# A change to a kernel

A Trainium2 kernel in raw Bass. Each change is traced through the code before it is run; then its result is given, and at the end why.

## The inputs

From the reference program:

~~~python
D_MODEL = 1024
BATCH = 1
SEQ = 512
DEPTH = 2
DEC_BATCH = 1
DEC_SEQ = 64
PAST_LEN = 1024
CHUNK = 64
N_MIXERS = 2
N_A = (DEPTH + 1) // 2
N_B = DEPTH // 2
SGU_CHUNK = 128
D_SGU = 2 * D_MODEL
SGU_GROUP_DIM = 128
SGU_GROUPS = D_SGU // SGU_GROUP_DIM
N_HEADS = 16
Q_LORA = 384
KV_LORA = 256
NOPE_DIM = 64
ROPE_DIM = 32
V_DIM = 64
QK_DIM = NOPE_DIM + ROPE_DIM
ATTN_SCALE = 1.0 / math.sqrt(QK_DIM)
ROPE_BASE = 10000.0
Q_BLOCK = 128
D_FF = 4 * D_MODEL
EPS = 1e-6
NEG_INF = -1e30
kernel_name = 'streaming_sgu_mla_hybrid_step'
_drawn_inputs = setup_inputs
def setup_inputs(seed: int = 0) -> dict:
    key = jax.random.key(seed)
    ks = jax.random.split(key, 24)
    def nrm(k, shape, scale):
        return jax.random.normal(k, shape, jnp.float32) * scale
    def gain(k, shape):
        return 1.0 + 0.1 * jax.random.normal(k, shape, jnp.float32)
    return {
        'x_prompt': nrm(ks[0], (BATCH, SEQ, D_MODEL), 1.0),
        'x_sample': nrm(ks[1], (DEC_BATCH, DEC_SEQ, D_MODEL), 1.0),
        'cache_kv_latent': nrm(ks[2], (N_B, DEC_BATCH, PAST_LEN, KV_LORA), 1.0),
        'cache_k_rope': nrm(ks[3], (N_B, DEC_BATCH, PAST_LEN, ROPE_DIM), 1.0),
        'mix_norm_g': gain(ks[4], (DEPTH, D_MODEL)),
        'mlp_norm_g': gain(ks[5], (DEPTH, D_MODEL)),
        'sgu_w_in': nrm(ks[6], (N_A, D_MODEL, 2 * D_SGU), D_MODEL ** -0.5),
        'sgu_norm_g': gain(ks[7], (N_A, D_SGU)),
        'sgu_w_s': nrm(ks[8], (N_A, SGU_GROUPS, SGU_CHUNK, SGU_CHUNK), 0.5 * SGU_CHUNK ** -0.5),
        'sgu_b_s': gain(ks[9], (N_A, SGU_GROUPS, SGU_CHUNK)),
        'sgu_w_out': nrm(ks[10], (N_A, D_SGU, D_MODEL), D_SGU ** -0.5),
        'mla_w_in': nrm(ks[11], (N_B, D_MODEL, Q_LORA + KV_LORA + ROPE_DIM), D_MODEL ** -0.5),
        'mla_q_norm_g': gain(ks[12], (N_B, Q_LORA)),
        'mla_kv_norm_g': gain(ks[13], (N_B, KV_LORA)),
        'mla_w_uq': nrm(ks[14], (N_B, Q_LORA, N_HEADS * QK_DIM), Q_LORA ** -0.5),
        'mla_w_ukv': nrm(ks[15], (N_B, KV_LORA, N_HEADS * (NOPE_DIM + V_DIM)), KV_LORA ** -0.5),
        'mla_q_nope_g': gain(ks[16], (N_B, NOPE_DIM)),
        'mla_q_rope_g': gain(ks[17], (N_B, ROPE_DIM)),
        'mla_k_nope_g': gain(ks[18], (N_B, NOPE_DIM)),
        'mla_k_rope_g': gain(ks[19], (N_B, ROPE_DIM)),
        'mla_w_o': nrm(ks[20], (N_B, N_HEADS * V_DIM, D_MODEL), (N_HEADS * V_DIM) ** -0.5),
        'mlp_w_up': nrm(ks[21], (DEPTH, D_MODEL, D_FF), D_MODEL ** -0.5),
        'mlp_w_down': nrm(ks[22], (DEPTH, D_FF, D_MODEL), D_FF ** -0.5),
    }
def setup_inputs(seed=0):
    import zlib
    import numpy as np
    out = dict(_drawn_inputs(seed))
    spreads = {}
    factors = {'cache_k_rope': 3.539,
     'mla_q_norm_g': 8.0,
     'mla_q_nope_g': 8.0,
     'mla_q_rope_g': 8.0,
     'mla_k_nope_g': 8.0}
    for name, (base, spread) in spreads.items():
        noise = np.random.default_rng([zlib.crc32(name.encode()), seed]).standard_normal(out[name].shape)
        drawn = base * np.exp(spread * noise) if base else spread * noise
        out[name] = jnp.asarray(drawn.astype(out[name].dtype))
    for name, factor in factors.items():
        out[name] = (out[name] * factor).astype(out[name].dtype)
    return out
~~~

## The kernel

This version passes the check below. Parts that the changes do not touch are left out, as marked.

~~~python
from contextlib import ExitStack
import numpy as np
import concourse.bass as bass
from concourse import mybir
F32 = mybir.dt.float32
F32R = mybir.dt.float32r
ALU = mybir.AluOpType
ACT = mybir.ActivationFunctionType
AX_X = mybir.AxisListType.X
P = 128
D = 1024
KD = D // P
SEQ, DEC, PAST = 512, 64, 1024
T = SEQ + DEC
TH = T // 2
NT = 5
ROWS = [P] * 4 + [DEC]
# ... lines 18 to 21 left out
HEADS, NOPE, ROPE, VD = 16, 64, 32, 64
QK = NOPE + ROPE
QL, KL = 384, 256
KEYS = SEQ + PAST + DEC
KT_N = 13
# ... lines 27 to 30 left out
HG = 4
# ... lines 32 to 37 left out
U_MLP0 = 48
U_IN = 112
U_GRP = 120
U_O = 136
U_MLP1 = 144
UNITS = 208
# ... lines 44 to 56 stand in the diff
SCORE_BANK, PIECE_BANK, OUT_BANK = 0, 3, 6
OUTS = [("prompt", 0), ("sample", 0), ("prompt", 1), ("prompt", 2), ("sample", 1), ("prompt", 3)]
NO = len(OUTS)
def out_of(item):
    kind, a, _ = ITEMS[item]
    return OUTS.index((kind, a))
def stat_of(item):
# ... lines 64 to 71 stand in the diff
        ahead = 4 * a + blk + 3
        if kind == "prompt" and ahead < len(PROMPT):
            steps.append(("score", ITEMS.index(PROMPT[ahead])))
        steps.append(("turn", p))
        owed.append(p)
        if len(owed) > 2:
            steps.append(("pv", owed.pop(0)))
        if (kind, a, blk) == ("prompt", 2, 2):
            steps.append(("gather", 0))
    return steps + [("pv", p) for p in owed]
ORDER = attention_order()
# ... lines 83 to 91 stand in the diff
        _late = []
def score_banks():
    at, used, plan = 0, {}, {}
    for step in ORDER:
        if step[0] == "score" or step == ("gather", 0):
            n = 1 if step[0] == "score" else 2
            banks = [SCORE_BANK + (at + i) % RING for i in range(n)]
# ... lines 99 to 103 left out
def build_trunk(nc, xt, gains, stream, ws, bs, sgu_gcol, sgu_grow, cache_ct, cache_krt, lat_g, q_nope_g,
                q_rope_g, k_nope_g, rope_cs, mask_rows, out_x, out_kv, out_kr, out_v):
    with ExitStack() as ctx:
# ... lines 107 to 114 left out
        def place(name, shape, dt, at):
            return nc.alloc_sbuf_tensor_at(name, shape, dt, offset=at)
        def new(name, shape, dt=F32):
            return place(name, shape, dt, region(4 * int(np.prod(shape[1:]))))
        x = new("x", [P, KD, T])
        a_at = region(2 * 4 * KD * T)
        h_hi = place("h_hi", [P, KD, T], F32R, a_at)
# ... lines 122 to 128 stand in the diff
        lat = place("lat", [P, NT, QL + KL + ROPE], F32, b_at)
        LAT = QL + KL + ROPE
        lat_g_bc = place("lat_g_bc", [P, LAT], F32, b_at + 4 * NT * LAT)
        krr = place("krr", [P, NT, QK], F32, b_at + 4 * (NT + 1) * LAT)
        raw = new("raw", [P, SLOTS, UNIT])
        w_hi = new("w_hi", [P, SLOTS, UNIT], F32R)
# ... lines 135 to 141 stand in the diff
        cqT_lo = place("cqT_lo", [P, 3, T], F32R, v_at + 16 * KEYS + 12 * T)
        s_at = region(4 * KT_N * HG * VD)
        ws_sb = place("ws_sb", [P, 8, P], F32, s_at)
        b_bc = place("b_bc", [P, 8, P], F32, s_at + 4096)
        vn = place("vn", [P, 2, NT, P], F32, s_at + 8192)
        cache_raw = place("cache_raw", [P, 2, PAST], F32, s_at)
        vals = place("vals", [P, KT_N, HG * VD], F32, s_at)
        r_at = region(SCRATCH)
        bump = [r_at]
        def scratch(name, shape, dt=F32):
            at = bump[0]
            bump[0] += (4 * int(np.prod(shape[1:])) + 31) // 32 * 32
            assert bump[0] <= r_at + SCRATCH, name
            return place(name, shape, dt, at)
        rms_bc = scratch("rms_bc", [P, T])
        sq_sum = scratch("sq_sum", [P, T])
        act_t = scratch("act_t", [P, 2, T])
        mixed = scratch("mixed", [P, T])
        diag = scratch("diag", [P, NT, P])
        v_out = scratch("v_out", [DEC, DS])
        junk = scratch("junk", [P, 512])
        bump[0] = r_at
        q_tok = scratch("q_tok", [P, NT, HG, QK])
        rope_a = scratch("rope_a", [P, NT, HG, ROPE])
# ... lines 166 to 171 stand in the diff
        turned = scratch("turned", [P, RING, SEQ])
        o_tok = scratch("o_tok", [P, 2, NT, P])
        ident = new("ident", [P, P])
        ones = new("ones", [P, P])
        gains_sb = new("gains_sb", [P, 4, KD])
        sgu_g = new("sgu_g", [P, GROUPS])
        gq_row = new("gq_row", [P, ROPE])
        gq_col = new("gq_col", [P, 1])
        gk_col = new("gk_col", [P, 1])
        cs_q = new("cs_q", [P, 2, NT, ROPE])
# ... lines 182 to 192 left out
        rms_q = new("rms_q", [P, NT, HG, 3])
# ... lines 194 to 199 left out
        ps = ctx.enter_context(nc.psum_tensor("ps", [P, 8, 512], F32))
        x_loaded = [sem_of(f"x_loaded{k}") for k in range(KD)]
# ... lines 202 to 257 left out
        q_read = sem_of("q_read")
        q_step = sem_of("q_step")
        q_step_d = sem_of("q_step_d")
        rms_q_set = sem_of("rms_q_set")
        q_roped = sem_of("q_roped")
        q_ready = sem_of("q_ready")
        q_turned = sem_of("q_turned")
        qT_set = sem_of("qT_set")
# ... lines 266 to 271 left out
        k_ready = sem_of("k_ready")
        k_turned = sem_of("k_turned")
        kT_set = sem_of("kT_set")
        scored = sem_of("scored")
        max_set = sem_of("max_set")
        probs_set = sem_of("probs_set")
# ... lines 278 to 286 left out
        STAT = 7
# ... lines 288 to 294 left out
        def cols(t):
            return slice(t * P, t * P + ROWS[t])
        def bank_of(chunk, t):
            return t - 3 if t >= 3 else 2 + 3 * (chunk % 2) + t
        def key_rows(j):
            return P if j < KT_N - 1 else DEC
# ... lines 301 to 307 stand in the diff
        def sample_at(pair, kt):
            if pair == 0:
                return kt * P
            return DEC + kt * P if kt < 8 else 0
        def latent_bank(L):
# ... lines 313 to 315 left out
        def gather_psum(pair):
            banks = SCORE_PLAN[("gather", 0)][0] if pair == 0 else (5, 6)
# ... lines 318 to 323 left out
        def take_piece(eng, copy, p, g, piece_set):
            item, tiles = PIECES[p]
            w = len(tiles) * P
            eng.wait_ge(piece_turned, g * NP + (p + 1))
            if p >= RING:
                eng.wait_ge(pv_done, g * NP + (p - RING + 1))
            copy(turned[:, p % RING, 0:w], ps[:, PIECE_BANK + p % RING, 0:w]).then_inc(piece_set, 1)
# ... lines 331 to 344 left out
        def _(pool):
# ... lines 346 to 356 left out
            def split(u, n, i, first=False):
# ... lines 358 to 362 left out
                pool.wait_ge(raw_loaded[u], 16 if first else loads)
                nc.gpsimd.tensor_scalar(w_hi[:, u, :], raw[:, u, :], 1.0, 0.0, ALU.mult, ALU.add).then_inc(split_hi, 1)
# ... lines 365 to 372 left out
            def rope_products(tiles, rows):
                n = tiles.stop - tiles.start
                part = q_tok[0:rows, tiles, :, NOPE:QK]
                a, b = rope_a[0:rows, tiles], rope_b[0:rows, tiles]
                def table(which, lo, hi):
                    return cs_q[0:rows, which, tiles, lo:hi].unsqueeze(2).broadcast_to([rows, n, HG, hi - lo])
                h = ROPE // 2
                nc.gpsimd.tensor_tensor(a, part, table(0, 0, ROPE), ALU.mult).then_inc(q_step, 1)
                nc.gpsimd.tensor_tensor(b[:, :, :, 0:h], part[:, :, :, h:ROPE], table(1, 0, h),
                                        ALU.mult).then_inc(q_step, 1)
                nc.gpsimd.tensor_tensor(b[:, :, :, h:ROPE], part[:, :, :, 0:h], table(1, h, ROPE),
# ... lines 384 to 392 stand in the diff
                for u in range(SLOTS):
                    split(u, g * SLOTS + (U_GRP + SLOTS + u), g + (U_GRP + SLOTS) // SLOTS)
            with pool.Fori(U_O // SLOTS + 1, UNITS // SLOTS, 1) as i:
                for u in range(SLOTS):
                    split(u, i * SLOTS + u, i)
        @block.tensor
        def _(pe):
            filled, freed = pe.alloc_register("filled"), pe.alloc_register("freed")
            def three(out, l_hi, l_lo, r_hi, r_lo, first, last):
                nc.tensor.matmul(out, l_hi, r_hi, start=first, stop=False)
                nc.tensor.matmul(out, l_hi, r_lo, start=False, stop=False)
                return nc.tensor.matmul(out, l_lo, r_hi, start=False, stop=last)
            def feature_tile(u, f, n, operand, ready, count, middle=None):
# ... lines 406 to 409 left out
                for k in range(KD):
# ... lines 411 to 414 left out
                    for n2 in range(2):
                        tok = slice(n2 * TH, n2 * TH + TH)
                        last = three(tile_psum(u % 2)[:, n2, :], w_hi[:, u, k * P:(k + 1) * P],
                                     w_lo[:, u, k * P:(k + 1) * P], o_hi[:, k, tok], o_lo[:, k, tok],
                                     k == 0, k == KD - 1)
                last.then_inc(unit_done, 1)
            H = (h_hi, h_lo)
            HID = (hid_hi, hid_lo)
            def norm_sums(s):
                pe.wait_ge(sq_added, 9 * s + 9)
                for t in range(NT):
                    last = nc.tensor.matmul(ps[0:ROWS[t], STAT, t:t + 1], sq_sum[:, cols(t)], ones[:, 0:1],
                                            start=True, stop=True)
                last.then_inc(stat_summed, 1)
            def norm_spread(n):
                pe.wait_ge(diag_set, n + 1)
                for t in range(NT):
                    r = ROWS[t]
                    out = ps[:, 5, t * P:(t + 1) * P] if t < 4 else ps[:, 6, 0:DEC]
                    last = nc.tensor.matmul(out, ones[0:r, :], diag[0:r, t, 0:r], start=True, stop=True)
                last.then_inc(rms_spread, 1)
            def token_chunk(chunk, parity, first_unit, width, between=None, h_count=None, tiles=None):
                for j in range(4):
# ... lines 438 to 440 left out
                    for t in range(NT):
                        if j == 0:
                            pe.wait_ge(tok_read, chunk * 5 + t + (1 if t < 3 else 6))
                            if tiles is not None and t in (0, 3):
                                pe.wait_ge(tile_read, tiles + (1 if t == 0 else 2))
                        for k2 in range(2):
                            k = 2 * j + k2
                            w = slice(k2 * 512, k2 * 512 + width)
                            last = three(ps[0:ROWS[t], bank_of(parity, t), 0:width], h_hi[:, k, cols(t)],
                                         h_lo[:, k, cols(t)], w_hi[:, j, w], w_lo[:, j, w], k == 0, k == KD - 1)
                        if j == 3 and t < NT - 1:
                            last.then_inc(tok_done, 1)
                    last.then_inc(unit_done, 1)
# ... lines 454 to 465 left out
            with pe.Fori(0, 2, 1) as half:
# ... lines 467 to 469 left out
                with pe.Fori(0, 2, 1) as i:
                    for u in range(4):
# ... lines 472 to 479 left out
                        for t in range(NT):
                            r = ROWS[t]
                            out = ps[:, b, t * P:(t + 1) * P] if t < 4 else ps[:, b + 1, 0:DEC]
                            last = nc.tensor.matmul(out, vn[0:r, u % 2, t, :],
                                                    ws_sb[0:r, ds(m, 1), 0:r].rearrange("p o i -> p (o i)"),
                                                    start=True, stop=True)
                        last.then_inc(mix_done, 1)
# ... lines 487 to 511 left out
            def turn_latents(pieces):
                for L in pieces:
# ... lines 514 to 519 left out
                    for k in range(n_k):
                        last = nc.tensor.transpose(ps[:, latent_bank(L), k * P:k * P + r],
                                                   lat[0:r, t, at + k * P:at + (k + 1) * P], ident[0:r, 0:r])
                    last.then_inc(lat_turned, 1)
# ... lines 524 to 527 left out
            def gather(pair, g):
# ... lines 529 to 533 left out
                if pair == 0:
                    pe.wait_ge(probs_set, freed)
                prompt, sample = gather_psum(pair)
                for t in range(NT):
                    r = ROWS[t]
                    out = prompt[:, 0, t * P:(t + 1) * P] if t < 4 else sample[:, 0, :]
                    last = nc.tensor.transpose(out, o_tok[0:r, pair, t, :], ident[0:r, 0:r])
                    if t >= 3:
                        last.then_inc(o_gathered, 1)
            def head_group(g, first):
# ... lines 544 to 546 left out
                for k in range(3):
                    pe.wait_ge(split_lo, g * 4 + (U_GRP + k + 1))
                    for t in range(NT):
                        last = three(ps[0:ROWS[t], t, 0:HG * QK], cqT_hi[:, k, cols(t)], cqT_lo[:, k, cols(t)],
                                     w_hi[:, k, 0:HG * QK], w_lo[:, k, 0:HG * QK], k == 0, k == 2)
                        if k == 2 and t < NT - 1:
                            last.then_inc(q_done, 1)
                    last.then_inc(unit_done, 1)
# ... lines 555 to 559 left out
                if first:
                    pe.wait_ge(lat_split, 2 * NT)
                    pe.wait_ge(cache_split, 2)
                pe.wait_ge(split_lo, g * 4 + (U_GRP + 4))
                def turn_keys(j):
                    r = key_rows(j)
                    pe.reg_mov(filled, g * KT_N + (j + 1))
                    pe.reg_mov(freed, g * KT_N + (j - 1) if j >= 2 else g * NT + NT)
                    pe.wait_ge(ident_set, 1)
# ... lines 569 to 576 stand in the diff
                    r = key_rows(j)
                    keys = slice(key_at(j), key_at(j) + r)
                    if j >= 4:
                        pe.wait_ge(k_ready, g * KT_N + (j - 3))
                    elif j == 3:
                        pe.wait_ge(q_read, g * NT + NT)
                    elif j and not first:
                        pe.wait_ge(hid_ready, g * 2 + B_O)
                    for k in range(2):
                        w = slice(k * 512, (k + 1) * 512)
# ... lines 587 to 595 stand in the diff
                            out = ps[0:QK, 0, t * P:(t + 1) * P] if t < 4 else ps[0:QK, 1, 0:DEC]
# ... lines 597 to 606 stand in the diff
                            pe.reg_mov(freed, g * NT + (t - 1))
                        pe.wait_ge(ident_set, 1)
                        pe.wait_ge(q_ready, filled)
                        if t >= 2:
                            pe.wait_ge(qT_set, freed)
                        for h in range(HG):
                            last = nc.tensor.transpose(ps[0:QK, t % 2, h * P:h * P + rq], q_tok[0:rq, t, h, :],
                                                       ident[0:rq, 0:rq])
                        last.then_inc(q_turned, 1)
                def score(i):
# ... lines 617 to 624 stand in the diff
                        pe.wait_ge(probs_set, g * NI + (before[1] + 1))
                    rows = slice(blk * P, (blk + 1) * P)
                    if blk:
                        nc.tensor.matmul(ps[:, bank, 0:blk * P], qT[0:QK, a, rows], kT[0:QK, a, 0:blk * P],
                                         start=True, stop=True)
# ... lines 630 to 635 stand in the diff
                            at = sample_at(pair, kt)
                            out = sample_scores(pair)[hh * 64:hh * 64 + 64, at:at + width]
                            keys = SEQ + kt * P
                            return nc.tensor.matmul(out, qT[0:QK, 2 * pair + hh, SEQ:T],
                                                    kT[0:QK, 2 * pair + hh, keys:keys + width],
                                                    start=True, stop=True)
                        for hh in range(2):
                            part(pair, hh, 0, 512)
                            last = part(pair, hh, 4, 512)
                        if pair == 0:
                            for owner, hh in ((0, 0), (0, 1), (1, 0), (1, 1)):
                                last = part(owner, hh, 8, DEC)
                        last.then_inc(scored, 1)
# ... lines 649 to 655 stand in the diff
                    pe.wait_ge(ident_set, 1)
                    pe.wait_ge(probs_set, filled)
                    if p >= RING:
                        pe.wait_ge(piece_set(p - RING), freed)
                    for n, kt in enumerate(tiles):
                        if kind == "prompt":
                            src, w = probs[:, (4 * a + blk) % RING, kt * P:(kt + 1) * P], P
                        else:
                            w = min(P, SKEYS - kt * P)
                            src = probs_s[:, a, sample_at(a, kt):sample_at(a, kt) + w]
                        last = nc.tensor.transpose(ps[0:w, PIECE_BANK + p % RING, n * P:(n + 1) * P], src, ident[:])
                    last.then_inc(piece_turned, 1)
                def times_values(p):
                    item, tiles = PIECES[p]
                    kind, a, blk = ITEMS[item]
                    o = out_of(item)
                    new_output = o >= 2 and tiles[0] == 0 and (kind == "sample" or blk == 0)
# ... lines 673 to 683 left out
                    for n, kt in enumerate(tiles):
                        if kind == "prompt":
                            last = nc.tensor.matmul(ps[:, out_bank(o), blk * VD:(blk + 1) * VD],
                                                    turned[:, p % RING, n * P:(n + 1) * P],
                                                    vals[:, kt, a * VD:(a + 1) * VD],
                                                    start=(kt == 0), stop=(kt == blk))
                        else:
                            w = min(P, SKEYS - kt * P)
                            for hh in range(2):
                                h = 2 * a + hh
                                last = nc.tensor.matmul(ps[hh * 64:hh * 64 + 64, out_bank(o), 0:VD],
                                                        turned[0:w, p % RING, n * P + hh * 64:n * P + hh * 64 + 64],
# ... lines 696 to 702 stand in the diff
                for step, n in ORDER:
                    if step == "score":
                        score(n)
                    elif step == "samples":
                        score_samples()
                    elif step == "key":
                        turn_keys(n)
# ... lines 710 to 725 left out
        def _(dve):
# ... lines 727 to 734 left out
            def norm_diagonal(s):
                dve.wait_ge(rms_set, s + 1)
                for t in range(NT):
                    r = ROWS[t]
                    last = nc.vector.tensor_scalar(diag[0:r, t, 0:r], ident[0:r, 0:r], rms_tok[0:r, t:t + 1], None,
                                                   ALU.mult)
                last.then_inc(diag_set, 1)
# ... lines 742 to 770 left out
            nc.vector.tensor_scalar(ss_v1[:], ss_v1[:], 1.0 / DS, EPS, ALU.mult, ALU.add).then_inc(rms_v_step, 1)
# ... lines 772 to 775 left out
            def gate(half):
                dve.wait_ge(half_loaded, half * 48 + 48)
                with dve.Fori(0, 2, 1) as i:
                    for u in range(4):
# ... lines 780 to 783 left out
                        for tiles, r in ((slice(0, 4), P), (slice(4, 5), DEC)):
                            n = tiles.stop - tiles.start
                            nc.vector.tensor_tensor(vn[0:r, slot, tiles, :], v[0:r, tiles, ds(g * P, P)],
                                                    rms_v[0:r, tiles].unsqueeze(2).broadcast_to([r, n, P]),
                                                    ALU.mult).then_inc(vn_ready, 1)
                        dve.wait_ge(unit_done, f + (U_SGU + 1))
                        nc.vector.tensor_tensor(halves(act_t[:, slot, :]), tile_psum(slot), halves(rms_bc[:]),
                                                ALU.mult).then_inc(tile_read, 1)
# ... lines 792 to 794 left out
                        nc.vector.scalar_tensor_tensor(
                            out=mixed[:, 0:SEQ].rearrange("p (c i) -> p c i", c=4),
                            in0=ps[:, b, :].rearrange("p (c i) -> p c i", c=4), scalar=sgu_g[:, ds(g, 1)],
                            in1=bias.broadcast_to([P, 4, P]), op0=ALU.mult, op1=ALU.add).then_inc(mix_read, 1)
# ... lines 799 to 804 left out
                        nc.vector.tensor_tensor(mixed[:], mixed[:], act_t[:, slot, :], ALU.mult).then_inc(y_set, 1)
# ... lines 806 to 819 left out
            nc.vector.scalar_tensor_tensor(out=v_out[:], in0=v[0:DEC, 4, :], scalar=rms_v[0:DEC, 4:5],
                                           in1=v_out[:], op0=ALU.mult, op1=ALU.mult).then_inc(v_out_set, 1)
# ... lines 822 to 824 left out
            def mlp(f0, n0, b0, s, spread_n, last_s):
# ... lines 826 to 828 left out
                def up(q):
                    with dve.Fori(0, 2, 1) as i:
                        for u in range(4):
                            m = i * 4 + u
                            dve.wait_ge(unit_done, q * 16 + m + (n0 + 1))
                            nc.vector.scalar_tensor_tensor(
                                out=halves(act_t[:, u % 2, :]), in0=tile_psum(u % 2), scalar=0.0,
                                in1=halves(rms_bc[:]), op0=ALU.max, op1=ALU.mult).then_inc(tile_read, 1)
# ... lines 837 to 848 left out
            nc.vector.memset(krr[:, :, 0:NOPE], 0.0).then_inc(krr_step, 1)
            nc.vector.scalar_tensor_tensor(out=gq_col[0:NOPE, :], in0=gq_col[0:NOPE, :], scalar=SCALE,
                                           in1=gk_col[0:NOPE, :], op0=ALU.mult, op1=ALU.mult).then_inc(gq_step, 1)
            nc.vector.memset(gq_col[NOPE:QK, :], SCALE).then_inc(gq_step, 1)
            nc.vector.tensor_tensor(cs_q[:, 0], cs_sb[:, 0], gq_row[:].unsqueeze(1).broadcast_to([P, NT, ROPE]),
                                    ALU.mult).then_inc(gq_step, 1)
            for lo, other in ((0, half), (half, 0)):
                nc.vector.tensor_tensor(cs_q[:, 1, :, lo:lo + half], cs_sb[:, 1, :, lo:lo + half],
                                        gq_row[:, other:other + half].unsqueeze(1).broadcast_to([P, NT, half]),
                                        ALU.mult).then_inc(gq_step, 1)
# ... lines 859 to 864 left out
            def norm_latents(which, steps, roots, sums_wanted):
# ... lines 866 to 870 left out
                dve.wait_ge(lat_step, steps + len(which))
# ... lines 872 to 874 left out
                for w in which:
                    at, width = parts[w]
                    for t in range(NT):
                        r = ROWS[t]
                        piece = lat[0:r, t, at:at + width]
                        nc.vector.scalar_tensor_tensor(out=piece, in0=piece, scalar=rms_lat[0:r, w, t:t + 1],
                                                       in1=lat_g_bc[0:r, at:at + width], op0=ALU.mult,
                                                       op1=ALU.mult).then_inc(lat_ready, 1)
# ... lines 883 to 892 left out
            def rotate_rope_key():
                dve.wait_ge(lat_ready, 3 * NT)
                for tiles, r in ((slice(0, 4), P), (slice(4, 5), DEC)):
                    k_in = lat[0:r, tiles, QL + KL:QL + KL + ROPE]
                    a, b = rope_a[0:r, tiles, 0, :], rope_b[0:r, tiles, 0, :]
                    nc.vector.tensor_tensor(a, k_in, cs_sb[0:r, 0, tiles, :], ALU.mult).then_inc(krr_step, 1)
                    nc.vector.tensor_tensor(b[:, :, 0:half], k_in[:, :, half:ROPE], cs_sb[0:r, 1, tiles, 0:half],
                                            ALU.mult).then_inc(krr_step, 1)
                    nc.vector.tensor_tensor(b[:, :, half:ROPE], k_in[:, :, 0:half], cs_sb[0:r, 1, tiles, half:ROPE],
                                            ALU.mult).then_inc(krr_step, 1)
                dve.wait_ge(krr_step, 7)
                for tiles, r in ((slice(0, 4), P), (slice(4, 5), DEC)):
                    nc.vector.tensor_tensor(krr[0:r, tiles, NOPE:QK], rope_a[0:r, tiles, 0, :],
                                            rope_b[0:r, tiles, 0, :], ALU.add).then_inc(krr_step, 1)
# ... lines 907 to 909 left out
            def gather(pair, g):
                kt = g * 2 + pair
                prompt, sample = gather_psum(pair)
# ... lines 913 to 915 left out
                nc.vector.tensor_tensor(hid_lo[:, ds(kt, 1), SEQ:T], sample,
                                        hid_hi[:, ds(kt, 1), SEQ:T].bitcast(F32), ALU.subtract).then_inc(hid_ready, 1)
            dve.wait_ge(gq_step, 5)
            def head_group(g, first):
# ... lines 920 to 924 left out
                for t in range(NT):
                    r = ROWS[t]
                    dve.wait_ge(q_sq_set, g * NT + (t + 1))
                    nc.vector.reduce_sum(ss_q[0:r, t].rearrange("p h s -> p (h s)"),
                                         q_sq[0:r, t % 2, :].rearrange("p (s c) -> p s c", c=ROPE),
                                         AX_X).then_inc(q_step_d, 1)
                dve.wait_ge(q_step_d, g * 9 + 5)
                nc.vector.tensor_tensor(ss_q2[:], ss_q[:, :, :, 0], ss_q[:, :, :, 1], ALU.add).then_inc(q_step_d, 1)
                dve.wait_ge(q_step_d, g * 9 + 6)
                nc.vector.tensor_scalar(ss_q[:, :, :, 0:2], ss_q2[:].unsqueeze(3).broadcast_to([P, NT, HG, 2]),
                                        1.0 / NOPE, EPS, ALU.mult, ALU.add).then_inc(q_step_d, 1)
                nc.vector.tensor_scalar(ss_q[:, :, :, 2], ss_q[:, :, :, 2], 1.0 / ROPE, EPS, ALU.mult,
# ... lines 937 to 956 stand in the diff
                    dve.wait_ge(q_turned, g * NT + (t + 1))
                    nc.vector.tensor_scalar(
                        qT[0:QK, :, cols(t)], ps[0:QK, t % 2, :].rearrange("p (h c) -> p h c", h=HG)[:, :, 0:r],
                        gq_col[0:QK, 0:1], None, ALU.mult).then_inc(qT_set, 1)
# ... lines 961 to 966 stand in the diff
                    dve.wait_ge(k_step, base + 1)
                    nc.vector.tensor_scalar(ss_k[:, j % 2], ss_k[:, j % 2], 1.0 / NOPE, EPS, ALU.mult,
# ... lines 969 to 983 stand in the diff
                    nc.vector.reduce_max(neg_max[:, at:at + 1], scores, AX_X, negate=True).then_inc(max_set, 1)
                for step, n in ORDER:
                    if step == "score":
# ... lines 987 to 1002 stand in the diff
                        dve.wait_ge(probs_set, g * NI + (item + 1))
                        nc.vector.reciprocal(inv_sums[:, i0:end], sums[:, i0:end]).then_inc(inv_sums_set, 1)
                        dve.wait_ge(inv_sums_set, g * NO + (o + 1))
                        dve.wait_ge(pv_done, g * NP + (n + 1))
                        if kind == "prompt":
                            at = (a % 2) * VD
                            nc.vector.tensor_tensor(
# ... lines 1010 to 1012 left out
                                ALU.mult).then_inc(o_read, 1)
                        else:
                            nc.vector.tensor_scalar(o_tok[0:DEC, a, 4, 0:VD], ps[0:DEC, out_bank(o), 0:VD],
                                                    inv_sums[0:DEC, i0:end], None, ALU.mult)
                            nc.vector.tensor_scalar(o_tok[0:DEC, a, 4, VD:2 * VD], ps[DEC:2 * DEC, out_bank(o), 0:VD],
                                                    inv_sums[DEC:2 * DEC, i0:end], None,
                                                    ALU.mult).then_inc(o_read, 1)
# ... lines 1020 to 1028 left out
        def _(act):
# ... lines 1030 to 1044 left out
            def operand_and_square(m, slot, s):
                nc.scalar.activation(h_hi[:, ds(m, 1), :], x[:, ds(m, 1), :], ACT.Copy,
                                     scale=gains_sb[:, s, ds(m, 1)]).then_inc(h_hi_set, 1)
                nc.scalar.activation(act_t[:, slot, :].unsqueeze(1), x[:, ds(m, 1), :], ACT.Square).then_inc(x_sq, 1)
# ... lines 1049 to 1051 left out
            def norm_take(n):
                act.wait_ge(rms_spread, n + 1)
                nc.scalar.copy(rms_bc[:, 0:SEQ], ps[:, 5, :]).then_inc(rms_bc_set, 1)
                nc.scalar.copy(rms_bc[:, SEQ:T], ps[:, 6, 0:DEC]).then_inc(rms_bc_set, 1)
# ... lines 1056 to 1082 left out
            def gate(half):
                with act.Fori(0, 2, 1) as i:
                    for u in range(4):
# ... lines 1086 to 1090 left out
                        nc.scalar.copy(hid_hi[:, ds(m, 1), :], mixed[:].unsqueeze(1)).then_inc(hid_hi_set, 1)
# ... lines 1092 to 1104 left out
            def mlp(f0, b0, n_sq, s, spread_n, last_s):
                norm_root(s)
                norm_take(spread_n)
                with act.Fori(0, 4, 1) as q:
                    with act.Fori(0, 2, 1) as i:
                        for u in range(4):
# ... lines 1111 to 1115 left out
                            nc.scalar.copy(hid_hi[:, ds(m, 1), :], act_t[:, u % 2, :].unsqueeze(1)).then_inc(
# ... lines 1117 to 1123 left out
            for k in range(2):
                nc.scalar.copy(cT_hi[:, k, SEQ:SEQ + PAST], cache_raw[:, k, :]).then_inc(cache_hi, 1)
# ... lines 1126 to 1160 left out
            act.dma_start(kT[NOPE:QK, :, SEQ:SEQ + PAST],
                          cache_krt.unsqueeze(1).broadcast_to([ROPE, HG, PAST])).then_inc(rows_loaded, 16)
            act.dma_start(kT[QK:QK + 1, :, 0:SEQ], mask_rows[0:1]).then_inc(rows_loaded, 16)
            act.dma_start(qT[QK:QK + 1, :, 0:SEQ], mask_rows[1:2]).then_inc(rows_loaded, 16)
            def take_rope_key():
                act.wait_ge(kr_turned, 1)
                nc.scalar.copy(kT[NOPE:QK, :, 0:SEQ],
                               ps[NOPE:QK, 0:1, :].broadcast_to([ROPE, HG, SEQ])).then_inc(kr_set, 1)
                act.wait_ge(kr_turned, 2)
                nc.scalar.copy(kT[NOPE:QK, :, SEQ + PAST:KEYS],
                               ps[NOPE:QK, 1:2, 0:DEC].broadcast_to([ROPE, HG, DEC])).then_inc(kr_set, 1)
# ... lines 1172 to 1175 left out
                act.dma_start(out_kv[SEQ:T, :], lat[0:DEC, 4, QL:QL + KL]).then_inc(stored, 16)
                act.dma_start(out_kr[0:SEQ, :].rearrange("(t p) c -> p t c", p=P),
                              krr[:, 0:4, NOPE:QK]).then_inc(stored, 16)
                act.dma_start(out_kr[SEQ:T, :], krr[0:DEC, 4, NOPE:QK]).then_inc(stored, 16)
            def gather(pair, g):
                kt = g * 2 + pair
                prompt, sample = gather_psum(pair)
                act.wait_ge(stored, 16 * 5)
                act.wait_ge(o_gathered, g * 4 + (2 * pair + 2))
                nc.scalar.copy(hid_hi[:, ds(kt, 1), 0:SEQ], prompt)
                nc.scalar.copy(hid_hi[:, ds(kt, 1), SEQ:T], sample).then_inc(hid_hi_set, 1)
            def head_group(g, first):
# ... lines 1188 to 1191 left out
                for t in range(NT):
                    r = ROWS[t]
                    if t < NT - 1:
                        act.wait_ge(q_done, g * (NT - 1) + (t + 1))
                    else:
                        act.wait_ge(unit_done, g * 4 + (U_GRP + 3))
# ... lines 1198 to 1203 stand in the diff
                def take_keys(j):
                    r = key_rows(j)
# ... lines 1206 to 1217 stand in the diff
                        act.wait_ge(unit_done, g * 4 + (U_GRP + 4))
                    if j >= 2:
                        act.wait_ge(k_step, g * (3 * KT_N) + (3 * (j - 2) + 1))
                    nc.scalar.activation(k_sq[0:r, j % 2, :], ps[0:r, b, 0:HG * NOPE], ACT.Square).then_inc(k_sq_set, 1)
                    nc.scalar.copy(vals[0:r, j, :], ps[0:r, b, HG * NOPE:512]).then_inc(vals_set, 1)
# ... lines 1223 to 1236 stand in the diff
                    nc.scalar.activation(dst, src, ACT.Exp, bias=neg_max[:, at:at + 1],
                                         accum_out=sums[:, at:at + 1]).then_inc(probs_set, 1)
                for step, n in ACT_ORDER:
                    if step == "score":
                        _, a, blk = ITEMS[n]
                        i = 4 * a + blk
                        w = (blk + 1) * P
                        if i >= RING:
                            before = max(p for p, (item, _) in enumerate(PIECES) if item == ITEMS.index(PROMPT[i - RING]))
                            act.wait_ge(piece_turned, g * NP + (before + 1))
# ... lines 1247 to 1253 stand in the diff
                        take_piece(act, nc.scalar.copy, n, g, piece_even)
                    elif step == "gather":
                        gather(n, g)
            head_group(0, True)
            with act.Fori(1, NG, 1) as g:
# ... lines 1259 to 1265 left out
            act.wait_ge(stored, 16 * (5 + KD))
# ... lines 1267 to 1298 left out
        both = np.concatenate([kv[:, heads, :NOPE].reshape(KL, -1), kv[:, heads, NOPE:].reshape(KL, -1)], 1)
# ... lines 1300 to 1361 left out
~~~

## The check

Each version is built for the chip and then run in the instruction-level simulator with its race detector on. The run must end, and the outputs must be finite and agree with the reference within bounds. A version can fail by a data race, a semaphore race, a deadlock, NaN or inf, wrong values, a read of memory that it has not written, or a refusal by the build. The simulator fills memory that was never written with NaN and refuses most reads of bytes that still belong to an earlier tile.

## Change 1, to the kernel above

~~~diff
--- before.py
+++ after.py
@@ -44,13 +44,15 @@
 F_SGU, F_MLP0, F_O, F_MLP1 = 0, 32, 96, 104
 B_SGU, B_MLP0, B_O, B_MLP1 = 0, 16, 48, 56
 PROMPT = [("prompt", h, b) for h in range(HG) for b in range(4)]
-ITEMS = PROMPT[:2] + [("sample", 0, 0), ("sample", 1, 0)] + PROMPT[2:]
+ITEMS = PROMPT[:3] + [("sample", 0, 0), ("sample", 1, 0)] + PROMPT[3:]
 NI = len(ITEMS)
+SAMPLE_ITEM = 3
 PIECES = []
 for _h in range(HG):
-    PIECES += [(ITEMS.index(("prompt", _h, b)), list(range(b + 1))) for b in range(4)]
-    if _h % 2 == 0:
-        PIECES += [(ITEMS.index(("sample", _h // 2, 0)), list(range(3 * n, 3 * n + 3))) for n in range(3)]
+    for _b in range(4):
+        PIECES.append((ITEMS.index(("prompt", _h, _b)), list(range(_b + 1))))
+        if _h % 2 and _b < 3:
+            PIECES.append((ITEMS.index(("sample", _h // 2, 0)), list(range(3 * _b, 3 * _b + 3))))
 NP = len(PIECES)
 EVEN_PIECES = (NP + 1) // 2
 RING = 3
@@ -64,8 +66,8 @@
     kind, a, blk = ITEMS[item]
     return 4 * a + blk if kind == "prompt" else 4 * HG + a
 def attention_order():
-    steps = [("score", 0), ("score", 1), ("key", KT_N - 2), ("key", KT_N - 1), ("samples", 0),
-             ("score", ITEMS.index(PROMPT[2]))]
+    steps = [("key", KT_N - 3), ("score", 0), ("score", 1), ("key", KT_N - 2), ("score", 2), ("key", KT_N - 1),
+             ("samples", 0)]
     owed = []
     for p, (item, _) in enumerate(PIECES):
         kind, a, blk = ITEMS[item]
@@ -83,9 +85,12 @@
 ACT_ORDER = []
 _late = []
 for _step in ORDER:
-    if _step[0] == "score" and _step[1] > ITEMS.index(PROMPT[2]):
+    if _step[0] == "score":
         _late.append(_step)
         continue
+    if _step[0] == "samples":
+        ACT_ORDER += _late
+        _late = []
     ACT_ORDER.append(_step)
     if _step[0] == "turn":
         ACT_ORDER += _late
@@ -122,7 +127,6 @@
         h_lo = place("h_lo", [P, KD, T], F32R, a_at + 4 * KD * T)
         kT = place("kT", [P, HG, KEYS], F32, a_at)
         qT = place("qT", [P, HG, T], F32, a_at + 4 * HG * KEYS)
-        k_norm = place("k_norm", [P, 2, HG, NOPE], F32, a_at + 4 * HG * (KEYS + T))
         b_at = region(2 * 4 * KD * T)
         hid_hi = place("hid_hi", [P, KD, T], F32R, b_at)
         hid_lo = place("hid_lo", [P, KD, T], F32R, b_at + 4 * KD * T)
@@ -135,7 +139,6 @@
         w_lo = new("w_lo", [P, SLOTS, UNIT], F32R)
         v_at = region(4 * NT * DS)
         v = place("v", [P, NT, DS], F32, v_at)
-        assert k_norm is not None and 4 * HG * (KEYS + T) + 8 * HG * NOPE <= 8 * KD * T
         cT_hi = place("cT_hi", [P, 2, KEYS], F32R, v_at)
         cT_lo = place("cT_lo", [P, 2, KEYS], F32R, v_at + 8 * KEYS)
         cqT_hi = place("cqT_hi", [P, 3, T], F32R, v_at + 16 * KEYS)
@@ -166,6 +169,7 @@
         rope_b = scratch("rope_b", [P, NT, HG, ROPE])
         k_sq = scratch("k_sq", [P, 2, HG * NOPE])
         q_sq = scratch("q_sq", [P, 2, HG * QK])
+        k_norm = scratch("k_norm", [P, 3, HG, NOPE])
         bump[0] = r_at
         probs = scratch("probs", [P, RING, SEQ])
         probs_s = scratch("probs_s", [P, 2, SKEYS])
@@ -301,7 +305,7 @@
         def key_at(j):
             return j * P
         def key_bank(j):
-            return (7, 5, 6, 4)[j % 4]
+            return (7, 5, 6, 2)[j % 4]
         def sample_scores(pair):
             at = 3 * 512 if pair == 0 else 8 * 512 - SKEYS
             return ps[:].rearrange("p b c -> p (b c)")[:, at:at + SKEYS]
@@ -384,9 +388,16 @@
                                         ALU.mult).then_inc(q_step, 1)
             with pool.Fori(0, NG, 1) as g:
                 pool.wait_ge(q_read, g * NT + NT)
+                pool.wait_ge(rms_q_set, g + 1)
+                for t in range(NT):
+                    r = ROWS[t]
+                    q3 = q_tok[0:r, t].rearrange("p h (s c) -> p (h s) c", c=ROPE)
+                    w3 = rms_q[0:r, t].rearrange("p h s -> p (h s)").unsqueeze(2).broadcast_to([r, 3 * HG, ROPE])
+                    nc.gpsimd.tensor_tensor(q3, q3, w3, ALU.mult).then_inc(q_step, 1)
+                pool.wait_ge(q_step, g * 11 + 5)
                 rope_products(slice(0, 4), P)
                 rope_products(slice(4, 5), DEC)
-                pool.wait_ge(q_step, g * 6 + 6)
+                pool.wait_ge(q_step, g * 11 + 11)
                 for tiles, rows in ((slice(0, 4), P), (slice(4, 5), DEC)):
                     nc.gpsimd.tensor_tensor(q_tok[0:rows, tiles, :, NOPE:QK], rope_a[0:rows, tiles],
                                             rope_b[0:rows, tiles], ALU.add).then_inc(q_ready, 1)
@@ -569,8 +580,8 @@
                     pe.wait_ge(k_ready, filled)
                     pe.wait_ge(kT_set if j >= 2 else q_read, freed)
                     for pair in range(2):
-                        last = nc.tensor.transpose(ps[:, 2 + j % 2, pair * P:pair * P + r],
-                                                   k_norm[0:r, j % 2, 2 * pair:2 * pair + 2, :].rearrange(
+                        last = nc.tensor.transpose(ps[:, 3 + j % 2, pair * P:pair * P + r],
+                                                   k_norm[0:r, j % 3, 2 * pair:2 * pair + 2, :].rearrange(
                                                        "p h c -> p (h c)"), ident[0:r, 0:r])
                     last.then_inc(k_turned, 1)
                 for j in range(KT_N):
@@ -587,9 +598,9 @@
                         last = three(ps[0:r, key_bank(j), :], cT_hi[:, k, keys], cT_lo[:, k, keys],
                                      w_hi[:, 3, w], w_lo[:, 3, w], k == 0, k == 1)
                     last.then_inc(kv_done if j < KT_N - 1 else unit_done, 1)
-                    if j >= 2:
-                        turn_keys(j - 2)
-                    if first and j == 6:
+                    if j >= 3:
+                        turn_keys(j - 3)
+                    if first and j == 4:
                         pe.wait_ge(krr_step, 9)
                         for t in range(NT):
                             rk = ROWS[t]
@@ -597,10 +608,10 @@
                             last = nc.tensor.transpose(out, krr[0:rk, t, :], ident[0:rk, 0:rk])
                             if t >= 3:
                                 last.then_inc(kr_turned, 1)
-                    if j >= 8:
-                        if first and j == 8:
+                    if 7 <= j < 7 + NT:
+                        if first and j == 7:
                             pe.wait_ge(kr_set, 2)
-                        t = j - 8
+                        t = j - 7
                         rq = ROWS[t]
                         pe.reg_mov(filled, g * 2 + 2)
                         if t >= 2:
@@ -617,8 +628,9 @@
                     _, a, blk = ITEMS[i]
                     (bank,), (before,) = SCORE_PLAN[("score", i)]
                     if before is None:
+                        pe.wait_ge(qT_set, g * NT + max(2, i + 1))
                         if bank == SCORE_BANK + 2:
-                            pe.wait_ge(kT_set, g * KT_N + KT_N)
+                            pe.wait_ge(k_ready, g * KT_N + (KT_N - 1))
                     elif before[0] == "gather":
                         pe.wait_ge(hid_ready, g * 2 + (B_O + 1))
                     else:
@@ -630,6 +642,7 @@
                     nc.tensor.matmul(ps[:, bank, rows], qT[0:QK + 1, a, rows], kT[0:QK + 1, a, rows],
                                      start=True, stop=True).then_inc(scored, 1)
                 def score_samples():
+                    pe.wait_ge(qT_set, g * NT + NT)
                     pe.wait_ge(kT_set, g * KT_N + KT_N)
                     for pair in range(2):
                         def part(pair, hh, kt, width):
@@ -649,7 +662,7 @@
                 def turn(p):
                     item, tiles = PIECES[p]
                     kind, a, blk = ITEMS[item]
-                    needed = item + 1 if p >= RING else max(item + 1, 3 if p < 2 else 4)
+                    needed = item + 1 if p >= RING else max(item + 1, SAMPLE_ITEM + (1 if p < 2 else 2))
                     pe.reg_mov(filled, g * NI + needed)
                     if p >= RING:
                         pe.reg_mov(freed, g * pieces_by(p - RING) + ((p - RING) // 2 + 1))
@@ -696,7 +709,6 @@
                                                         vals[0:w, 4 + kt, h * VD:(h + 1) * VD],
                                                         start=(kt == 0), stop=(kt == 8))
                     last.then_inc(pv_done, 1)
-                pe.wait_ge(qT_set, g * NT + NT)
                 if first:
                     pe.wait_ge(rows_loaded, 48)
                 pe.wait_ge(kT_set, g * KT_N + 4)
@@ -937,20 +949,13 @@
                                         ALU.add).then_inc(q_step_d, 1)
                 dve.wait_ge(q_step_d, g * 9 + 8)
                 nc.vector.reciprocal(ss_q[:], ss_q[:]).then_inc(q_step_d, 1)
-                def norm_queries(t):
-                    r = ROWS[t]
-                    dve.wait_ge(rms_q_set, g + 1)
-                    nc.vector.tensor_tensor(q_tok[0:r, t].rearrange("p h (s c) -> p (h s) c", c=ROPE),
-                                            ps[0:r, t, 0:HG * QK].rearrange("p (s c) -> p s c", c=ROPE),
-                                            rms_q[0:r, t].rearrange("p h s -> p (h s)").unsqueeze(2).broadcast_to(
-                                                [r, 3 * HG, ROPE]), ALU.mult).then_inc(q_read, 1)
                 def norm_keys(j):
                     r = key_rows(j)
                     dve.wait_ge(rms_k_set, g * KT_N + (j + 1))
-                    if j >= 2:
-                        dve.wait_ge(k_turned, g * KT_N + (j - 1))
+                    if j >= 3:
+                        dve.wait_ge(k_turned, g * KT_N + (j - 2))
                     nc.vector.tensor_tensor(
-                        k_norm[0:r, j % 2], ps[0:r, key_bank(j), 0:HG * NOPE].rearrange("p (h c) -> p h c", h=HG),
+                        k_norm[0:r, j % 3], ps[0:r, key_bank(j), 0:HG * NOPE].rearrange("p (h c) -> p h c", h=HG),
                         rms_k[0:r, j % 2].unsqueeze(2).broadcast_to([r, HG, NOPE]), ALU.mult).then_inc(k_ready, 1)
                 def take_queries(t):
                     r = ROWS[t]
@@ -961,6 +966,8 @@
                 for j in range(KT_N):
                     r = key_rows(j)
                     base = g * (3 * KT_N) + 3 * j
+                    if j >= 1:
+                        norm_keys(j - 1)
                     dve.wait_ge(k_sq_set, g * KT_N + (j + 1))
                     nc.vector.reduce_sum(ss_k[0:r, j % 2], k_sq[0:r, j % 2].rearrange("p (h c) -> p h c", h=HG),
                                          AX_X).then_inc(k_step, 1)
@@ -969,15 +976,9 @@
                                             ALU.add).then_inc(k_step, 1)
                     dve.wait_ge(k_step, base + 2)
                     nc.vector.reciprocal(ss_k[:, j % 2], ss_k[:, j % 2]).then_inc(k_step, 1)
-                    if j >= 1:
-                        norm_keys(j - 1)
-                    if j < 3:
-                        for t in ((0, 1), (2, 3), (4,))[j]:
-                            norm_queries(t)
-                    if j >= 9:
-                        take_queries(j - 9)
+                    if 7 <= j < 7 + NT:
+                        take_queries(j - 7)
                 norm_keys(KT_N - 1)
-                take_queries(NT - 1)
                 def row_max(i, scores):
                     dve.wait_ge(scored, g * NI + (i + 1))
                     at = stat_of(i)
@@ -987,16 +988,16 @@
                         w = (ITEMS[n][2] + 1) * P
                         row_max(n, ps[:, SCORE_PLAN[(step, n)][0][0], 0:w])
                     elif step == "samples":
-                        row_max(2, sample_scores(0))
-                        dve.wait_ge(probs_set, g * NI + 3)
-                        row_max(3, sample_scores(1))
+                        row_max(SAMPLE_ITEM, sample_scores(0))
+                        dve.wait_ge(probs_set, g * NI + (SAMPLE_ITEM + 1))
+                        row_max(SAMPLE_ITEM + 1, sample_scores(1))
                     elif step == "turn" and n % 2:
                         take_piece(dve, nc.vector.tensor_copy, n, g, piece_odd)
                     elif step == "pv":
-                        item = PIECES[n][0]
-                        if n != NP - 1 and out_of(PIECES[n + 1][0]) == out_of(item):
+                        item, tiles = PIECES[n]
+                        kind, a, blk = ITEMS[item]
+                        if not (blk == 3 or tiles[-1] == 8):
                             continue
-                        kind, a, blk = ITEMS[item]
                         o = out_of(item)
                         end = stat_of(item) + 1
                         i0 = end - 4 if kind == "prompt" else end - 1
@@ -1198,6 +1199,8 @@
                     if t >= 2:
                         act.wait_ge(q_step_d, g * 9 + (t - 1))
                     nc.scalar.activation(q_sq[0:r, t % 2, :], ps[0:r, t, 0:HG * QK], ACT.Square).then_inc(q_sq_set, 1)
+                    nc.scalar.copy(q_tok[0:r, t].rearrange("p h c -> p (h c)"),
+                                   ps[0:r, t, 0:HG * QK]).then_inc(q_read, 1)
                 def key_root(j):
                     act.wait_ge(k_step, g * (3 * KT_N) + (3 * j + 3))
                     nc.scalar.activation(rms_k[:, j % 2], ss_k[:, j % 2], ACT.Sqrt).then_inc(rms_k_set, 1)
@@ -1206,12 +1209,14 @@
                     act.wait_ge(k_turned, g * KT_N + (j + 1))
                     for hh in range(2):
                         to = kT[0:NOPE].rearrange("p (a b) n -> p a b n", b=2)[:, :, hh, key_at(j):key_at(j) + r]
-                        last = nc.scalar.copy(to, ps[hh * NOPE:(hh + 1) * NOPE, 2 + j % 2, 0:2 * P].rearrange(
+                        last = nc.scalar.copy(to, ps[hh * NOPE:(hh + 1) * NOPE, 3 + j % 2, 0:2 * P].rearrange(
                             "p (a c) -> p a c", a=2)[:, :, 0:r])
                     last.then_inc(kT_set, 1)
                 for j in range(KT_N):
                     r = key_rows(j)
                     b = key_bank(j)
+                    if j >= 1:
+                        key_root(j - 1)
                     if j < KT_N - 1:
                         act.wait_ge(kv_done, g * (KT_N - 1) + (j + 1))
                     else:
@@ -1223,14 +1228,12 @@
                     if j == 0:
                         act.wait_ge(q_step_d, g * 9 + 9)
                         nc.scalar.activation(rms_q[:], ss_q[:], ACT.Sqrt).then_inc(rms_q_set, 1)
-                    if j >= 1:
-                        key_root(j - 1)
-                    if j >= 3:
-                        take_keys(j - 3)
-                    if first and j == 7:
+                    if j >= 4:
+                        take_keys(j - 4)
+                    if first and j == 5:
                         take_rope_key()
                 key_root(KT_N - 1)
-                take_keys(KT_N - 3)
+                take_keys(KT_N - 4)
                 def exponentials(i, dst, src):
                     act.wait_ge(max_set, g * NI + (i + 1))
                     at = stat_of(i)
@@ -1247,7 +1250,7 @@
                         exponentials(n, probs[:, i % RING, 0:w], ps[:, SCORE_PLAN[(step, n)][0][0], 0:w])
                     elif step == "samples":
                         for pair in range(2):
-                            exponentials(2 + pair, probs_s[:, pair, :], sample_scores(pair))
+                            exponentials(SAMPLE_ITEM + pair, probs_s[:, pair, :], sample_scores(pair))
                     elif step == "key":
                         take_keys(n)
                     elif step == "turn" and n % 2 == 0:
~~~

### Trace

1. The diff in order, no judgement.
 - `ITEMS`: samples move to items 3 and 4; `SAMPLE_ITEM = 3`.
 - `PIECES`: sample pieces alternate with the prompt pieces of heads 1 and 3.
 - `attention_order`: key 10, score 0, score 1, key 11, score 2, key 12, samples.
 - `ACT_ORDER`: early scores are deferred until "samples".
 - `k_norm`: moves from `a_at` to scratch, 3 slots.
 - `key_bank`: j % 4 == 3 takes bank 2 instead of 4; key transposes use banks 3 and 4 instead of 2 and 3.
 - Pool: multiplies `q_tok` by `rms_q` in place; `q_step` becomes 11 per group.
 - PE: `turn_keys(j - 3)`, rope key at j == 4, query transposes at j = 7..11.
 - PE: `score` waits on `qT_set` for `max(2, i + 1)` and, for bank 2, on `k_ready`; the wait `qT_set >= g * NT + NT` ahead of the attention loop is removed and reappears only in `score_samples`.
 - DVE: `norm_queries` removed; `norm_keys(j - 1)` moves first; `take_queries(j - 7)`.
 - DVE: sample row maxima renumbered; new test for when an output is read.
 - ACT: copies `q_tok`; `key_root` earlier, `take_keys(j - 4)`, rope key at j == 5.

2. Item and piece numbering. Pieces: 0..3 prompt 0; 4, 6, 8, 10 prompt 1; 5, 7, 9 sample 0; 11..14 prompt 2; 15, 17, 19, 21 prompt 3; 16, 18, 20 sample 1. `NP` stays 22. Outputs finish at pieces 3, 9, 10, 14, 20, 21, which is the `OUTS` order 0..5, so the waits on `inv_sums_set` at `o + 1` still count. The test `blk == 3 or tiles[-1] == 8` picks exactly those six. The output bank function and the `o_read` wait are left out.

3. `turn` needs. Pieces 0 and 1 wait `probs_set` >= 4, piece 2 >= 5. Sample 0 spans columns 1536..2624 (banks 3, 4, and 64 columns of 5); sample 1 spans 3008..4096 (end of 5, then 6, 7). `pv 0`, the first write into an output bank, follows `turn 2` on PE, behind the wait for 5. Closed.

4. `ACT_ORDER`: key 10, key 11, key 12, scores 0, 1, 2, samples, then turn 0, score 5. PE's `score 0..2` do not wait on ACT exponentials, and `score_samples` wants `kT_set` 13, which ACT gives before any exponential. No cycle here.

5. Scratch overlay. First layout: `q_tok` 0..7680, `rope_a` to 10240, `rope_b` to 12800, `k_sq` to 14848, `q_sq` to 17920, `k_norm` 3 x 256 x 4 = 3072 to 20992. Second: `probs` 0..6144, `probs_s` to 14848, `turned` to 20992, `o_tok` to 26112. `o_tok` already reached 26112, so the first layout still fits. Does `turned` overwrite live `k_norm`? It is written only after `piece_turned`, and PE turns key 12 before samples and turn 0. Closed by that PE order.

6. Query path. ACT copies five tiles into `q_tok`, `q_read` reaches 5; Pool waits it and `rms_q_set` g + 1, makes five products, waits `q_step` 11g + 5, six rope products, waits 11g + 11, two sums raise `q_ready` to 2g + 2, which PE waits on before each transpose. All Pool operands are SBUF, so PSUM stays untouched by Pool. Closed.

7. Key pipeline. `norm_keys(3)` waits `k_turned` 1, given by `turn_keys(0)` at PE j = 3, before key 4 is needed. `turn_keys(9)` at j = 12 waits `k_ready` 10 and `kT_set` 8; ACT's `take_keys(7)` runs at its j = 11. ACT `key_root(j - 1)` waits `k_step` 3j, from DVE trip j - 1. No cycle. Bank 2 at key 3 waits `q_read` 5, after ACT's last read of the query banks.

8. Banks 0 and 1 between query transposes and scores. Transposes write `ps[0:QK, t % 2, ...]`: t = 0..4 go to banks 0, 1, 0, 1, 0. DVE reads them in `take_queries(t)`, `ps[0:QK, t % 2, :]`, raising `qT_set` to t + 1. Scores 0, 1, 2 take banks 0, 1, 2 from `SCORE_BANK + (at + i) % RING`. Is `score 0`'s write into bank 0 ordered after `take_queries(4)`, bank 0's last reader?

9. With `before` None, the printed wait is `qT_set >= g * NT + max(2, 0 + 1)`, so g * 5 + 2. The fifth read needs g * 5 + 5. The value 2 is already implied, since transpose t = 4 waited for 3. The removed `pe.wait_ge(qT_set, g * NT + NT)` was the one that covered this.

10. Can another PE wait supply the order? DVE trip 11 runs `norm_keys(10)` (`k_ready` 11), sums and reciprocal (`k_step` 36), then `take_queries(4)`; `norm_keys(11)` (`k_ready` 12) follows in trip 12. PE after transpose t = 4 (j = 11): key 12 waits `k_ready` 9; `turn_keys(9)` waits `k_ready` 10 and `kT_set` 8; then `kT_set` 4 and, in the first group, `rows_loaded`; then key 10 waits `k_ready` 11 and `kT_set` 9. `k_ready` 11 precedes `take_queries(4)`. `kT_set` 9 comes from ACT's `take_keys(8)` in trip 12, after `key_root(11)`, which waited `k_step` 36: DVE's reciprocal, still before `take_queries(4)`. `k_ready` 12 lies past it, but PE first waits for that in key 11, after scores 0 and 1.

11. So `score 0`'s matmul on `ps[:, 0, 0:128]` and DVE's read of bank 0 (four heads, 64 columns each, head 0 at columns 0..63) have no order, on overlapping bytes. The Trainium skill's PSUM page states that TensorE writing while VectorE reads one bank and quadrant is a hardware error, to be guarded by semaphore. Score 1 in bank 1 is safe: `take_queries(3)` is in DVE trip 10, before `k_ready` 11. Score 2 in bank 2 waits `k_ready` 12, after DVE's read of key 11 there.

12. Sample scores. `qT_set` 5 and `kT_set` 13 are both waited; key 12 in bank 7 and the turned keys in banks 3 and 4 are consumed by then. Closed.

13. Weighing. No space, count or cycle fault was found. The unordered pair in bank 0 exists in every head group on every schedule, whether or not timing makes the two overlap, and a detector that follows orderings would report it before values matter. The forecast is a data race on PSUM bank 0 between `take_queries(4)` and `score 0`.

Verdict before the run: it fails with a data race (chance of passing: 8 in 100).

### Result

The version failed with a data race.

~~~text
PsumBankConflict: PSUM bank conflict (core 0): PE WRITE(ps) and the earlier DVE READ(ps) both use PSUM bank 0, partitions 0-31, and nothing orders them: the earlier instruction is DVE instruction #406 and engine PE is only synchronized with DVE instructions through #405.
Prior Instruction I-7150 : DVE TensorScalarPtr wait:S[q_turned]>=5 out=[dt.float32@qT_53_set+512:[[2304, 96], [576, 4], [1, 64]]] in=[dt.float32@ps_set:[[4096, 96], [128, 4], [1, 64]], dt.float32@gq_col_94_set:[[1, 96], [1, 1]]] op0=AluOpType.mult reverse0=False op1=AluOpType.bypass reverse1=False apply_transpose=False is_tensor_scalar_addr=False is_scalar_tensor_tensor=False is_tensor_tensor_scan=False negate_second_output=False  update:S[qT_set]++1
Current Instruction I-3260 :  PE Matmult wait:S[qT_set]>=2 out=[dt.float32@ps_set:[[4096, 128], [1, 128]]] in=[dt.float32@kT_52_set:[[6400, 97], [1, 128]], dt.float32@qT_53_set:[[2304, 97], [1, 128]]] start_tensor_calc=True stop_tensor_calc=True tile_size=(128, 128) tile_position=(0, 0)  update:S[scored]++1
~~~

## Trying a fix

Steps 9 to 11 found this fault. DVE #406, waiting `q_turned` >= 5, is group 0's `take_queries(4)` reading bank 0; PE I-3260 is `score 0`, released at `qT_set` >= 2 by `max(2, i + 1)`. Bank 0 needs count 5, after tile 4's read.

~~~diff
--- before.py
+++ after.py
@@ -629,5 +629,5 @@
                     (bank,), (before,) = SCORE_PLAN[("score", i)]
                     if before is None:
-                        pe.wait_ge(qT_set, g * NT + max(2, i + 1))
+                        pe.wait_ge(qT_set, g * NT + NT)
                         if bank == SCORE_BANK + 2:
                             pe.wait_ge(k_ready, g * KT_N + (KT_N - 1))
~~~

`take_queries(4)` raises `qT_set` to 5g + 5, so `score 0` now follows bank 0's last reader, and score 1 follows bank 1's. No cycle appears: DVE trip 11 needs only key 11's product, `k_turned` 8 and query transpose 4, all issued on PE before `score 0`. The key and score interleaving stays. The remaining risk is a second fault hidden behind this one, perhaps in a left-out wait at the group boundary; the printed orders show none. Chance of passing: 88 in 100.

The patched version passed the check.

The run confirms that a full `qT_set` count before `score 0` clears the race, and the check found no second fault behind it; the patched version was not run on a chip. The patch cures the fault. It gives up only the narrowed query count; scores 0 to 2 still go between keys 10, 11 and 12. Scores 1 and 2 gain no real order, being behind `score 0` on PE, and the same wait in `score_samples` is now redundant.

## Why change 1 failed

The waits that precede a PSUM write on its queue must between them cover the earlier readers on other engines of the bank, in the quadrants written, as well as the data that the instruction reads. The rule comes from the message and from the Trainium skill's PSUM page. Before the change, the full `qT_set` wait ahead of the attention loop protected bank 0.

On a chip. A chip is exposed whenever the write and the read overlap; not run.

The trace in hindsight. The forecast of the first run was right. Steps 8 to 11 decided it and hold: step 10 exhausted the other PE waits down to the reciprocal just before the read. Step 8 took score 0's bank from the formula while part of `score_banks` is left out; the message confirms it. Step 2 left the output bank function and the `o_read` wait open, and the failing run settles neither; the patched version carries the same lines and passed. The steps on scratch overlay, numbering and key pipeline agree with the patched version, which keeps those lines.

To carry over. When a full-count wait is narrowed to the data an instruction reads, check separately that the new count, or another wait on that queue, also covers the last reader of the PSUM bank that the instruction overwrites.
